# A change to a kernel

A Trainium2 kernel in raw Bass. Each change is traced through the code before it is run; then its result is given, and at the end why.

## The inputs

From the reference program:

~~~python
D_MODEL = 1024
BATCH = 1
SEQ = 512
DEPTH = 1
D_CONV = D_MODEL // 2
CONV_W = 3
D_RWKV = D_MODEL // 2
HEAD_SIZE = 64
N_HEADS = D_RWKV // HEAD_SIZE
DECAY_LORA = 64
ICLR_LORA = 64
GATE_LORA = 128
GN_EPS = 64e-5
D_FF = 2816
RMS_EPS = 1e-6
COLS_A = 3 * D_CONV
COLS_B = 3 * D_RWKV + DECAY_LORA + ICLR_LORA + GATE_LORA
COLS_G = 2 * D_MODEL
COLS_IN = COLS_A + COLS_B + COLS_G
SPLIT_B = [D_RWKV, 2 * D_RWKV, 3 * D_RWKV, 3 * D_RWKV + DECAY_LORA, 3 * D_RWKV + DECAY_LORA + ICLR_LORA]
_first_inputs = first_inputs
_narrow_inputs = first_inputs
DEPTH_2 = 2
GRID_W = 64
MIX_WIDTH = 2 * D_MODEL
FOURIER_WIDTH = MIX_WIDTH // 2
N_FOURIER_GROUPS = 4
FOURIER_GROUP = FOURIER_WIDTH // N_FOURIER_GROUPS
ATTN_WIDTH = MIX_WIDTH - FOURIER_WIDTH
HEAD_DIM = 128
N_Q_HEADS = ATTN_WIDTH // HEAD_DIM
N_KV_HEADS = 2
Q_PER_KV = N_Q_HEADS // N_KV_HEADS
KV_WIDTH = N_KV_HEADS * HEAD_DIM
Q_BLOCK = 128
ROPE_THETA = 10000.0
ROPE_AXIS_DIM = HEAD_DIM // 2
N_RNN_BLOCKS = 16
def setup_inputs(seed=0):
    out = dict(first_inputs(seed))
    for name, value in second_inputs(seed + 1).items():
        if name != "x":
            out[name + "_2"] = value
    return out
def setup_inputs(seed=0):
    import zlib
    import numpy as np
    out = dict(_drawn_inputs(seed))
    spreads = {}
    factors = {'even_norm_2': 8.0,
     'even_w_in_2': 5.885,
     'fourier_w_2': 5.977,
     'q_gain_2': 8.0,
     'k_gain_2': 8.0,
     'even_w_out_2': 5.898,
     'odd_norm_2': 64.0,
     'odd_w_in_2': 26.776,
     'conv_w_2': 27.6,
     'conv_b_2': 64.0,
     'gate_a_w_2': 64.0,
     'gate_a_b_2': 64.0,
     'gate_x_w_2': 60.144,
     'gate_x_b_2': 64.0,
     'rglru_lambda_2': 64.0,
     'odd_w_out_2': 26.592,
     'final_norm_2': 8.091}
    for name, (base, spread) in spreads.items():
        noise = np.random.default_rng([zlib.crc32(name.encode()), seed]).standard_normal(out[name].shape)
        drawn = base * np.exp(spread * noise) if base else spread * noise
        out[name] = __import__('jax').numpy.asarray(drawn.astype(out[name].dtype))
    for name, factor in factors.items():
        out[name] = (out[name] * factor).astype(out[name].dtype)
    return out
~~~

## The kernel

This version passes the check below. Parts that the changes do not touch are left out, as marked.

~~~python
from contextlib import ExitStack
import concourse.bass as bass
from concourse import mybir
ACT = mybir.ActivationFunctionType
ALU = mybir.AluOpType
AX_X = mybir.AxisListType.X
F32 = mybir.dt.float32
FR = mybir.dt.float32r
I32 = mybir.dt.int32
I8 = mybir.dt.int8
P = 128
T = 512
D = 1024
KD = D // P
KF = 2816 // P
BLK = 8
HEADS, HS = 8, 64
NJ = HEADS * HS // P
CH = 128
NCH = T // CH
LEVELS = 7
QT = T // P
NRB = 16
INV_SQRT_E = 0.6065306597126334
COLS = {}
_at = 0
for _name, _n in (
    ("ffn1_norm", 8), ("mix_norm", 8), ("ffn2_norm", 8), ("final_norm", 8), ("even_norm_2", 8),
    ("odd_norm_2", 8), ("final_norm_2", 8), ("conv_w", 12), ("mu_b", 14), ("w0", 4), ("a0", 4),
    ("k_k", 4), ("k_a", 4), ("r_k", 4), ("ln_x_w", 4), ("ln_x_b", 4), ("q_gain_2", 1), ("k_gain_2", 1),
    ("conv_w_2", 64), ("conv_b_2", 16), ("gate_a_b_2", 32), ("gate_x_b_2", 32), ("rglru_lambda_2", 32),
    ("eps_rms", 1), ("eps_gn", 1),
):
    COLS[_name] = _at
    _at += _n
NCOLS = _at
N_UP, N_DOWN = 2 * KF, KF
N_MIX, N_CONV, N_GATES, N_MERGE, N_WO = 14, 12, 16, 8, 8
K0, R0, V0 = 2, 6, 10
GATES = 4
N_PAIR, N_QK, N_HALF, N_RNN = 16, 10, 8, 32
NBLOCKS = 2 * (N_UP + N_DOWN) + N_MIX + N_CONV + N_GATES + N_MERGE + N_WO + N_PAIR + N_QK + 2 + 8 + 2 * N_HALF + N_RNN + 16
def col(par, name, i=0, n=1):
    return par[:, bass.ds(COLS[name] + i, n)]
def tile(buf, i):
    return buf[:, bass.ds(i, 1), :].rearrange("p a t -> p (a t)")
class Chain:
    def __init__(self, eng, sem):
        self.eng, self.sem, self.base, self.k, self.at = eng, sem, 0, 0, None
    def link(self, ins):
        ins.then_inc(self.sem, 1)
        self.k += 1
        self.eng.wait_ge(self.sem, self.base + self.k if self.at is None else self.at + (self.base + self.k))
    def enter(self, i, per):
        self.base, self.k, self.per, self.at = self.base + self.k, 0, per, i * per
    def leave(self, trips):
        assert self.k == self.per, (self.k, self.per)
        self.base, self.k, self.at = self.base + trips * self.per, 0, None
def program(nc, gate_store, xT, wstream, params, mats, masks, lora, gup, rope, dft_c, dft_s, fw, fw_mid, rgates, outT):
    with ExitStack() as ctx:
        def sb(name, shape, dt=F32, on=ctx):
            return on.enter_context(nc.sbuf_tensor(name, shape, dt))
        def sem(name):
            return ctx.enter_context(nc.semaphore(name))
        ps = ctx.enter_context(nc.psum_tensor("ps", [P, 8, T], F32))
        x = sb("x", [P, KD, T])
        w_raw = sb("w_raw", [P, 2, BLK * P])
        w_hi = sb("w_hi", [P, 2, BLK * P], FR)
        w_lo = sb("w_lo", [P, 2, BLK * P], FR)
        par = sb("par", [P, NCOLS])
        mat = sb("mat", [P, 4, P])
        ones, bones, ident, perm = (mat[:, k, :] for k in range(4))
        lev8 = sb("lev8", [P, LEVELS, 2, P], I8)
        tri8 = sb("tri8", [P, 4, P], I8)
        sq = sb("sq", [P, 2, T])
        root = sb("root", [P, 1, T])
        rinv = sb("rinv", [P, 1, T])
        tmp = sb("tmp", [P, 2, T])
        h_hi = sb("h_hi", [P, KD, T], FR)
        h_lo = sb("h_lo", [P, KD, T], FR)
        with ExitStack() as a:
            hid_hi = sb("hid_hi", [P, KF, T], FR, a)
            hid_lo = sb("hid_lo", [P, KF, T], FR, a)
            gate_s = sb("gate_s", [P, 2, T], F32, a)
            hid_t = sb("hid_t", [P, 2, T], F32, a)
            m32 = sb("m32", [P, (LEVELS * 2 + 4) * P], I32, a)
        with ExitStack() as a:
            scores = sb("scores", [P, HEADS, 4, P], F32, a)
            xx = sb("xx", [P, HEADS, 2, P], F32, a)
            t1 = sb("t1", [P, HEADS, P], F32, a)
            ar = sb("ar", [P, NJ, 2, CH], F32, a)
# ... lines 92 to 168 left out
        nrm = {q: sem(f"norm_{q}") for q in ("x", "sq", "acc", "ss", "root", "hi", "h")}
        def x_at(k):
            return KD * (k - 1 if k < 5 else k)
        def h_at(k):
            return KD * (k if k < 3 else k - 1)
# ... lines 174 to 192 left out
        first = {}
# ... lines 194 to 221 left out
            def split(s):
                nc.gpsimd.tensor_scalar(w_hi[:, s, :], w_raw[:, s, :], 1.0, 0.0, ALU.mult, ALU.add).then_inc(w_hi_done, 1)
            def rest(s):
                nc.gpsimd.tensor_tensor(w_lo[:, s, :], w_raw[:, s, :], w_hi[:, s, :].bitcast(F32), ALU.subtract
                                        ).then_inc(w_split, 1)
# ... lines 227 to 240 left out
        def _(pe):
            mm = nc.tensor.matmul
            def mm3(out, s, k, hi, lo, start, stop, n=P):
                w = slice(k * n, (k + 1) * n)
                mm(out, w_hi[:, s, w], hi, start=start, stop=False)
                mm(out, w_hi[:, s, w], lo, start=False, stop=False)
                return mm(out, w_lo[:, s, w], hi, start=False, stop=stop)
            def dense(n, s, bank, hi, lo):
                pe.wait_ge(w_split, n + 1)
                for k in range(BLK):
                    last = mm3(ps[:, bank, :], s, k, hi[:, k, :], lo[:, k, :], k == 0, k == BLK - 1)
                last.then_inc(w_done, 1)
            def sum_squares(k):
                pe.wait_ge(nrm["acc"], (KD - 1) * (k + 1))
                mm(ps[:, 7, :], ones, root[:, 0, :], start=True, stop=True).then_inc(nrm["ss"], 1)
            def dense_first(k, n):
                pe.wait_ge(w_split, n + 1)
                for m in range(KD):
                    pe.wait_ge(nrm["h"], h_at(k) + m + 1)
                    last = mm3(ps[:, 0, :], 0, m, h_hi[:, m, :], h_lo[:, m, :], m == 0, m == KD - 1)
                last.then_inc(w_done, 1)
            def residual(name, nk, hi, lo, ready, base=0):
                def step(n, s, k, start, stop):
                    pe.wait_ge(ready, k + (base + 1))
                    pe.wait_ge(w_split, n + 1)
                    for m in range(KD):
                        last = mm3(ps[:, m, :], s, m, tile(hi, k), tile(lo, k), start, stop)
                    last.then_inc(w_done, 1)
                f = first[name]
                for k in range(2):
                    step(f + k, k, k, k == 0, False)
                with pe.Fori(0, nk // 2 - 2) as i:
                    for s in range(2):
                        step(2 * i + (f + 2 + s), s, 2 * i + (2 + s), False, False)
                for k in range(nk - 2, nk):
                    pe.wait_ge(ready, k + (base + 1))
                    pe.wait_ge(w_split, f + k + 1)
                for m in range(KD):
                    for k in range(nk - 2, nk):
                        last = mm3(ps[:, m, :], k % 2, m, hi[:, k, :], lo[:, k, :], False, k == nk - 1)
                        if m == KD - 1:
                            last.then_inc(w_done, 1)
                    if m < KD - 1:
                        last.then_inc(s_bank, 1)
            def ffn_up(k, name):
                q = ffn[k]
                f = first[name]
                dense_first(2 * k, f)
                dense(f + 1, 1, 1, h_hi, h_lo)
                sum_squares(2 * k)
                for s in range(2, 4):
                    dense(f + s, s % 2, s, h_hi, h_lo)
                with pe.Fori(0, KF // 2 - 1) as i:
                    for s in range(4):
                        pe.wait_ge(q["u"] if s % 2 else q["g"], 2 * i + (s // 2 + 1))
                        dense(4 * i + (f + 4 + s), s % 2, s, h_hi, h_lo)
# ... lines 297 to 330 left out
            def dense_part(n, s, bank, half):
                if half == 0:
                    pe.wait_ge(w_split, n + 1)
                for k in range(4 * half, 4 * half + 4):
                    last = mm3(ps[:, bank, :], s, k, h_hi[:, k, :], h_lo[:, k, :], k == 0, k == BLK - 1)
                if half == 1:
                    last.then_inc(w_done, 1)
# ... lines 338 to 426 left out
            for j in range(NJ):
                pe.wait_ge(po["sq"], j + 1)
                pe.wait_ge(po["yc"], NJ)
                mm(ps[:, j, :], bones, kk[:, j, :], start=True, stop=True).then_inc(po["var"], 1)
# ... lines 431 to 436 left out
            def merge_a(n, s):
                pe.wait_ge(w_split, n + 1)
                for k in range(NJ):
                    mm3(ps[:, 4 * s, :], s, k, ya_hi[:, k, :], ya_lo[:, k, :], k == 0, k == NJ - 1)
            def merge_b(s, ready=None):
                for k in range(NJ):
                    if ready is not None:
                        pe.wait_ge(ready, k + 1)
                    last = mm3(ps[:, 4 * s + 1, :], s, NJ + k, yb_hi[:, k, :], yb_lo[:, k, :], k == 0, k == NJ - 1)
                last.then_inc(w_done, 1)
            def merge(n, s):
                merge_a(n, s)
                merge_b(s)
            pe.wait_ge(po["root"], NJ)
            pe.wait_ge(po["rkv"], NJ)
            pe.wait_ge(po["ya"], NJ)
            for s in range(2):
                merge_a(f + s, s)
            for s in range(2):
                merge_b(s, po["done"])
            with pe.Fori(0, 3) as i:
                for s in range(2):
                    pe.wait_ge(po["mg_t"], 2 * i + (s + 1))
                    merge(2 * i + (f + 2 + s), s)
            pe.wait_ge(po["mg_t"], KD)
            residual("wo", KD, mg_hi, mg_lo, po["mg"])
            ffn_up(1, "up1")
            pe.wait_ge(ffn[1]["u"], KF)
            residual("down1", KF, hid_hi, hid_lo, ffn[1]["hid"])
            sum_squares(3)
            def pairs(name, ls, gs, behind_norm):
                f = first[name]
                if behind_norm:
                    dense_first(4, f)
                    dense(f + 1, 1, 1, h_hi, h_lo)
                    sum_squares(4)
                for s in range(2 if behind_norm else 0, 4):
                    dense(f + s, s % 2, s, h_hi, h_lo)
                with pe.Fori(0, 3) as i:
                    for s in range(4):
                        pe.wait_ge(gs if s % 2 else ls, 2 * i + (s // 2 + 1))
                        dense(4 * i + (f + 4 + s), s % 2, s, h_hi, h_lo)
            pairs("pair0", ev["l0"], ev["g0"], True)
            pe.wait_ge(ev["l0"], KD)
            pe.wait_ge(ev["r0"], KD)
            pe.wait_ge(ev["loaded"], 64)
            def channels(g):
                for t in range(QT):
                    if g >= 1:
                        pe.wait_ge(ev["chan"], QT * (g - 1) + t + 1)
                    for k in range(2):
                        last = mm(ps[:, t, 0:257], left[:, 2 * g + k, t * P:(t + 1) * P], dftc[:, k, :],
                                  start=(k == 0), stop=(k == 1))
                    last.then_inc(ev["chmm"], 1)
            def tokens(g):
                pe.wait_ge(ev["chan"], QT * (g + 1))
                if g >= 1:
                    pe.wait_ge(ev["fmix"], g)
                for part in range(2):
                    for t in range(QT):
                        last = mm(ps[:, 4, :], chan[:, t, P * part:P * part + P], dfts[:, part * QT + t, :],
                                  start=(part == 0 and t == 0), stop=(part == 1 and t == QT - 1))
                last.then_inc(ev["sqmm"], 1)
            def mixed(g):
                pe.wait_ge(ev["fmix"], g + 1)
                for e in range(2):
                    if g >= 1:
                        pe.wait_ge(ev["t"], 2 * g - 1 + e)
                    mm(ps[:, 6 + e, :], fws[:, (2 * g) * 2 + e, :], fmix[:, g, 0:T], start=True, stop=False)
                    mm(ps[:, 6 + e, :], fws[:, (2 * g + 1) * 2 + e, :], fmix[:, g, T:0:-1], start=False, stop=False)
                    mm(ps[:, 6 + e, :], fw128[0:4, 2 * g + e, :], ymid[0:4, :], start=False, stop=True
                       ).then_inc(ev["fwmm"], 1)
# ... lines 509 to 522 left out
            residual("eo0", KD, z_hi, z_lo, ev["z"])
            pe.wait_ge(nrm["x"], x_at(5))
            f = first["qk"]
            def project(n, s):
                if type(n) is not int or n >= 2:
                    pe.wait_ge(at["raw"], n - 1)
                dense(n + f, s, s, h_hi, h_lo)
            def sum_head(u):
                pe.wait_ge(at["sq"], u + 1)
                if type(u) is not int or u >= 1:
                    pe.wait_ge(at["root"], u)
                mm(ps[:, 2, :], ones, sq[:, 0, :], start=True, stop=True).then_inc(at["ssmm"], 1)
            def swap_halves(u, s):
                pe.wait_ge(at["qn"], u + 1)
                if type(u) is not int or u >= 1:
                    pe.wait_ge(at["qk"], u)
                mm(ps[:, 3, :], perm, qn[:, s, :], start=True, stop=True).then_inc(at["rot"], 1)
# ... lines 540 to 568 left out
            def score(v, g):
                pe.wait_ge(at["qr"], v + 1)
                if type(v) is not int or v >= 1:
                    pe.wait_ge(at["exp"], QT * v)
                for t in range(QT):
                    mm(ps[:, 4 + t, :], qr[:, g, t * P:(t + 1) * P], left[:, g, :], start=True, stop=True).then_inc(at["smm"], 1)
            def head_gate(v, s):
                if type(v) is not int or v >= 1:
                    pe.wait_ge(at["ag"], v)
                dense(v + first["ag"], s, 3, h_hi, h_lo)
            def turn(v, g):
                for t in range(QT):
                    pe.wait_ge(at["prob"], QT * v + (t + 1))
                    if type(v) is not int or QT * v + t >= 2:
                        pe.wait_ge(at["pt"], QT * v + (t - 1))
                    for k in range(QT):
                        last = nc.tensor.transpose(ps[:, t % 2, k * P:(k + 1) * P], prob[:, g, t, k * P:(k + 1) * P], ident)
                    last.then_inc(at["tr"], 1)
            def weigh(v, g):
                pe.wait_ge(at["pt"], QT * v + QT)
                if type(v) is not int or v >= 1:
                    pe.wait_ge(at["t"], v)
                for t in range(QT):
                    last = mm(ps[:, 2, :], vt[:, t, g * P:(g + 1) * P], probT[:, t, :], start=(t == 0), stop=(t == QT - 1))
                last.then_inc(at["pv"], 1)
            def head(v, g):
                score(v, g)
                head_gate(v, g)
                turn(v - 1, 1 - g)
                weigh(v - 1, 1 - g)
# ... lines 599 to 611 left out
            def gates(b, s):
                pe.wait_ge(rg[f"w{s}"], 8 * b + (16 - 8 * s))
                pe.wait_ge(rg["xc"], b + 1)
                if type(b) is not int or b >= 1:
                    pe.wait_ge(rg["ri"], 4 * b)
                for k in range(4):
                    last = mm(ps[:, 4 + k, :], rg_w[:, s, k, :], xc[:, s, :], start=True, stop=True)
                last.then_inc(rg["gmm"], 1)
# ... lines 620 to 623 left out
            dense(f + 3, 1, 3, h_hi, h_lo)
            pe.wait_ge(nrm["root"], 6)
            gates(0, 0)
            pe.wait_ge(rg["x"], 1)
# ... lines 628 to 649 left out
        def _(act):
            A = nc.scalar.activation
            own = Chain(act, a_chain)
            def norm(k, where, g=None):
                def x_stands(m):
                    if k > 0:
                        act.wait_ge(nrm["x"], x_at(k) + m + 1)
                    elif m % 2 == 0:
                        act.wait_ge(s_x[m // 2], 16)
                        act.wait_ge(s_par, 16)
                if where == "h":
                    for m in range(KD):
                        x_stands(m)
                        A(h_hi[:, m, :], x[:, m, :], ACT.Copy, scale=col(par, g, m)).then_inc(nrm["hi"], 1)
                for m in range(KD):
                    if where != "h":
                        x_stands(m)
                    if m >= 2:
                        act.wait_ge(nrm["acc"], (KD - 1) * k + max(1, m - 2))
                    A(sq[:, m % 2, :], x[:, m, :], ACT.Square).then_inc(nrm["sq"], 1)
                act.wait_ge(nrm["ss"], k + 1)
                A(root[:, 0, :], ps[:, 7, :], ACT.Sqrt, bias=col(par, "eps_rms"), scale=1.0 / D).then_inc(nrm["root"], 1)
            def ffn_up(k, name):
                q = ffn[k]
                with act.Fori(0, KF // 2) as i:
                    for s in range(2):
                        act.wait_ge(q["g"], 2 * i + (s + 1))
                        A(gate_s[:, s, :], gate_s[:, s, :], ACT.Silu).then_inc(q["silu"], 1)
                        act.wait_ge(q["t"], 2 * i + (s + 1))
                        act.sem_inc(s_act_pass, 1)
                        nc.scalar.copy(tile(hid_hi, 2 * i + s), hid_t[:, s, :]).then_inc(q["hi"], 1)
            norm(0, "h", "ffn1_norm")
            ffn_up(0, "up0")
            act.wait_ge(w_done, first["mix"])
            act.dma_start(lora_s, lora).then_inc(mx_s["small_loaded"], 16)
            act.dma_start(gup_s, gup).then_inc(mx_s["small_loaded"], 16)
            norm(1, "h", "mix_norm")
            act.wait_ge(mx_s["mix"], 2)
            A(sq[0:64, 0, :], mix[0:64, 0, :], ACT.Tanh).then_inc(mx_s["lora_in"], 1)
            nc.scalar.copy(tmp[64:128, 0, :], mix[64:128, 0, :]).then_inc(mx_s["lora_in"], 1)
            A(sq[:, 1, :], mix[:, 1, :], ACT.Sigmoid).then_inc(mx_s["lora_in"], 1)
            for n in range(4 * NJ):
                kind, j = n // NJ, n % NJ
                act.wait_ge(mx_s["lora_mm"], n + 1)
                bank = ps[:, 2 + n % 6, :]
                if kind == 0:
                    A(wd[:, j, :], bank, ACT.Sigmoid, bias=col(par, "w0", j)).then_inc(mx_s["lora_ev"], 1)
                elif kind == 1:
                    A(bb[:, j, :], bank, ACT.Sigmoid, bias=col(par, "a0", j)).then_inc(mx_s["lora_ev"], 1)
                elif kind == 2:
                    A(kroot[:, j, :], bank, ACT.Sqrt).then_inc(mx_s["lora_ev"], 1)
                else:
                    nc.scalar.copy(gg[:, j, :], bank).then_inc(mx_s["lora_ev"], 1)
            act.wait_ge(mx_s["lora_ev"], NJ)
            for j in range(NJ):
                A(wd[:, j, :], wd[:, j, :], ACT.Exp, scale=-INV_SQRT_E).then_inc(mx_s["kk_w"], 1)
            def chunk_inputs(c):
                if type(c) is not int or c >= 1:
                    act.wait_ge(rw["umm"], c)
                nc.scalar.copy(root[:, 0, :].rearrange("p (j t) -> p j t", j=NJ),
                               mix[:, V0:V0 + NJ, bass.ds(c * CH, CH)]).then_inc(rw["vc"], 1)
                if type(c) is int and c == 0:
                    act.wait_ge(mx_s["ya"], NJ)
                for h in range(HEADS):
                    for z in range(2):
                        last = nc.scalar.copy(xx[:, h, z, :], ident)
                last.then_inc(rw["reset"], 1)
            def gate_tile(c, n):
                act.wait_ge(mx_s["gd"], GATES * c + (n + 1))
                A(mix[:, n % 2, :], mix[:, n % 2, :], ACT.Sigmoid).then_inc(mx_s["gsig"], 1)
                act.wait_ge(mx_s["gsig"], GATES * c + (n + 1))
                act.dma_start(gate_store[bass.ds(GATES * c + n, 1)].rearrange("a p t -> p (a t)"), mix[:, n % 2, :]
                              ).then_inc(mx_s[f"spilled_{n % 2}"], 16)
            def chunk(c, follows=True):
# ... lines 724 to 737 left out
                act.wait_ge(rw["umm"], c + 1)
                nc.scalar.copy(sq[:, 1, :], ps[:, 0, :]).then_inc(rw["u"], 1)
                gate_tile(c, 1)
                if follows:
                    chunk_inputs(c + 1)
                gate_tile(c, 2)
                if not follows:
                    for j in range(NJ):
                        act.wait_ge(po["yc"], j + 1)
                        A(kk[:, j, :], wd[:, j, :], ACT.Square).then_inc(po["sq"], 1)
                gate_tile(c, 3)
            chunk_inputs(0)
# ... lines 750 to 760 left out
            for j in range(NJ):
                act.wait_ge(po["var"], j + 1)
                A(bb[:, j, :], ps[:, j, :], ACT.Sqrt, bias=col(par, "eps_gn"), scale=1.0 / HS).then_inc(po["root"], 1)
            for j in range(NJ):
                act.wait_ge(po["t"], j + 1)
                nc.scalar.copy(yb_hi[:, j, :], wd[:, j, :]).then_inc(po["hi"], 1)
            def merge(m, s, more):
                act.wait_ge(po["mg_t"], m + 1)
                act.sem_inc(s_act_pass, 1)
                nc.scalar.copy(tile(mg_hi, m), mt[:, s, 1, :]).then_inc(po["mg_hi"], 1)
                if more:
                    act.dma_start(sga[:, s], gate_store[bass.ds(2 * m + 4, 2)].rearrange("a p t -> p a t")
                                  ).then_inc(mx_s[f"refilled_{s}"], 16)
            with act.Fori(0, KD // 2 - 1) as i:
                for s in range(2):
                    merge(2 * i + s, s, True)
            for s in range(2):
                merge(KD - 2 + s, s, False)
            norm(2, "h", "ffn2_norm")
            ffn_up(1, "up1")
            act.wait_ge(w_done, first["pair0"])
            act.dma_start(dftc[:], dft_c).then_inc(ev["loaded"], 16)
            act.dma_start(dfts[:], dft_s).then_inc(ev["loaded"], 16)
            act.dma_start(fws[:], fw).then_inc(ev["loaded"], 16)
            act.dma_start(fw128[0:4], fw_mid).then_inc(ev["loaded"], 16)
            norm(3, "x")
            norm(4, "h", "even_norm_2")
            def pairs(gs, rs):
                with act.Fori(0, 4) as i:
                    for s in range(2):
                        act.wait_ge(gs, 2 * i + (s + 1))
                        act.sem_inc(s_act_pass, 1)
                        A(tile(right, 2 * i + s), tile(right, 2 * i + s), ACT.Silu).then_inc(rs, 1)
            pairs(ev["g0"], ev["r0"])
            for g in range(4):
                for t in range(QT):
                    act.wait_ge(ev["chmm"], QT * g + t + 1)
                    if g >= 1:
                        act.wait_ge(ev["sqmm"], g)
                    nc.scalar.copy(mid[:, t, g:g + 1], ps[:, t, 256:257]).then_inc(ev["mid"], 1)
                    nc.scalar.copy(chan[:, t, :], ps[:, t, 0:256]).then_inc(ev["chan"], 1)
            for g in range(4):
                for e in range(2):
                    act.wait_ge(ev["t"], 2 * g + e + 1)
                    nc.scalar.copy(z_hi[:, 2 * g + e, :], tmp[:, e, :]).then_inc(ev["hi"], 1)
            act.wait_ge(w_done, first["qk"])
            act.dma_start(rope_s[:], rope).then_inc(at["rope"], 16)
            def square_head(u):
                if type(u) is not int or u >= 1:
                    act.wait_ge(at["ssmm"], u)
                act.wait_ge(at["raw"], u + 1)
                act.sem_inc(s_act_pass, 1)
                A(sq[:, 0, :], tile(left, u), ACT.Square).then_inc(at["sq"], 1)
            def root_head(u):
                act.wait_ge(at["ssmm"], u + 1)
                if type(u) is not int or u >= 1:
                    act.wait_ge(at["qn"], u)
                A(root[:, 0, :], ps[:, 2, :], ACT.Sqrt, bias=col(par, "eps_rms"), scale=1.0 / P).then_inc(at["root"], 1)
            square_head(0)
            with act.Fori(0, 9) as i:
# ... lines 821 to 823 left out
            def copy_turned(v):
                if type(v) is not int or v >= 1:
                    act.wait_ge(at["pv"], v)
                for t in range(QT):
                    act.wait_ge(at["tr"], QT * v + (t + 1))
                    nc.scalar.copy(probT[:, :, t * P:(t + 1) * P], ps[:, t % 2, :].rearrange("p (k t) -> p k t", k=QT)
                                   ).then_inc(at["pt"], 1)
            def z_part(v):
                act.wait_ge(at["t"], v + 1)
                act.sem_inc(s_act_pass, 1)
                nc.scalar.copy(tile(z_hi, v), tmp[:, 1, :]).then_inc(at["hi"], 1)
            def exps(v, g):
                if type(v) is not int or v >= 2:
                    act.wait_ge(at["tr"], QT * v - QT)
                for t in range(QT):
                    act.wait_ge(at["max"], QT * v + (t + 1))
                    A(prob[:, g, t, :], ps[:, 4 + t, :], ACT.Exp, bias=mx[:, 16 * g + t:16 * g + t + 1], scale=P ** -0.5,
                      accum_out=mx[:, 16 * g + 4 + t:16 * g + 5 + t]).then_inc(at["exp"], 1)
            def silu(v, g):
                act.wait_ge(at["ag"], v + 1)
                A(right[:, g, :], right[:, g, :], ACT.Silu).then_inc(at["silu"], 1)
            def head(v, g):
                exps(v, g)
                copy_turned(v - 1)
                z_part(v - 1)
                silu(v, g)
# ... lines 850 to 863 left out
            def block_gates(b, s, acquire):
                act.wait_ge(rg["gmm"], b + 1)
                if acquire:
                    act.wait_ge(rg["y"], b - 1)
                for k in range(4):
                    name, d = ("gate_a_b_2", "gate_x_b_2")[k % 2], k // 2
                    A(ri[:, s, k, :], ps[:, 4 + k, :], ACT.Sigmoid, bias=col(par, name, b + 16 * d)).then_inc(rg["ri"], 1)
                act.dma_start(rg_w[:, s], rgates[bass.ds(b + 2, 1)].rearrange("a p k q -> p (a k) q")
                              ).then_inc(rg[f"w{s}"], 16)
            def pair_maps(b):
                for s in range(2):
                    act.wait_ge(rg["nla"], 2 * b + 2 * (s + 1))
                    for d in range(2):
                        A(aa[:, s, d, :], ri[:, s, 2 * d, :], ACT.Exp, scale=-1.0).then_inc(rg["a"], 1)
                    for d in range(2):
                        A(th[:, s, d, :], ri[:, s, 2 * d, :], ACT.Tanh).then_inc(rg["th"], 1)
                act.wait_ge(rg["th"], 2 * b + 4)
                for s in range(2):
                    for d in range(2):
                        A(ri[:, s, 2 * d, :], aa[:, s, d, :], ACT.Square).then_inc(rg["a2"], 1)
                for s in range(2):
                    for d in range(2):
                        act.wait_ge(rg["w"], 2 * b + (2 * s + d + 1))
                        A(th[:, s, d, :], th[:, s, d, :], ACT.Sqrt).then_inc(rg["root"], 1)
                for s in range(2):
                    act.wait_ge(rg["g"], b + (s + 1))
                    A(sgate[:, s, :], sgate[:, s, :], ACT.Silu).then_inc(rg["sg"], 1)
            def pair_values(b):
                for s in range(2):
                    act.wait_ge(rg["t"], b + (s + 1))
                    act.sem_inc(s_act_pass, 1)
                    nc.scalar.copy(tile(y_hi, b + s), th[:, s, 1, :]).then_inc(rg["hi"], 1)
            for s in range(2):
                block_gates(s, s, False)
# ... lines 898 to 908 left out
        def _(dve):
            V = nc.vector
            own = Chain(dve, v_chain)
            def norm(k, where, g):
                if where == "h":
                    for m in range(KD):
                        dve.wait_ge(nrm["hi"], h_at(k) + m + 1)
                        rest_of_h(m, g)
                sum_up(k)
                if where != "h":
                    done = s_out_t if where == "out" else nrm["x"]
                    for m in range(KD):
                        V.scalar_tensor_tensor(out=x[:, m, :], in0=x[:, m, :], scalar=col(par, g, m),
                                               in1=rinv[:, 0, :], op0=ALU.mult, op1=ALU.mult).then_inc(done, 1)
            def rest_of_h(m, g):
                V.scalar_tensor_tensor(out=h_lo[:, m, :], in0=x[:, m, :], scalar=col(par, g, m),
                                       in1=h_hi[:, m, :].bitcast(F32), op0=ALU.mult, op1=ALU.subtract
                                       ).then_inc(nrm["h"], 1)
            def sum_up(k):
                for m in range(1, KD):
                    dve.wait_ge(nrm["sq"], KD * k + m + 1)
                    if m >= 2:
                        dve.wait_ge(nrm["acc"], (KD - 1) * k + m - 1)
                    V.tensor_tensor(root[:, 0, :], sq[:, 0, :] if m == 1 else root[:, 0, :], sq[:, m % 2, :], ALU.add
                                    ).then_inc(nrm["acc"], 1)
                dve.wait_ge(nrm["root"], k + 1)
                own.link(V.reciprocal(rinv[:, 0, :], root[:, 0, :]))
            def divided(out, bank):
                return V.tensor_tensor(out, ps[:, bank, :], rinv[:, 0, :], ALU.mult)
            def ffn_up(k, name):
                q, f = ffn[k], first[name]
                with dve.Fori(0, KF // 2) as i:
                    own.enter(i, 0)
                    for s in range(2):
                        m = 2 * i + s
                        dve.wait_ge(w_done, 4 * i + (f + 2 * s + 1))
                        divided(gate_s[:, s, :], 2 * s).then_inc(q["g"], 1)
                        dve.wait_ge(w_done, 4 * i + (f + 2 * s + 2))
                        divided(hid_t[:, s, :], 2 * s + 1).then_inc(q["u"], 1)
                        dve.wait_ge(q["u"], m + 1)
                        dve.wait_ge(q["silu"], m + 1)
                        V.tensor_tensor(hid_t[:, s, :], gate_s[:, s, :], hid_t[:, s, :], ALU.mult).then_inc(q["t"], 1)
                        dve.wait_ge(q["hi"], m + 1)
                        V.tensor_tensor(tile(hid_lo, m), hid_t[:, s, :], tile(hid_hi, m).bitcast(F32), ALU.subtract
                                        ).then_inc(q["hid"], 1)
                        dve.wait_ge(q["hid"], m + 1)
                    own.leave(0)
            BANKS = {1: 0, 2: 1, 3: 2, 5: 3, 6: 4, 7: 5}
            def add_to_x(k, until, scale, g=None):
                for m in range(KD + 1):
                    if m < KD:
                        if m < KD - 1:
                            dve.wait_ge(s_bank, (KD - 1) * BANKS[k] + m + 1)
                        else:
                            dve.wait_ge(w_done, until)
                        V.scalar_tensor_tensor(out=x[:, m, :], in0=ps[:, m, :], scalar=scale, in1=x[:, m, :],
                                               op0=ALU.mult, op1=ALU.add).then_inc(nrm["x"], 1)
                    if g is not None and m >= 1:
                        n = {6: 5}.get(k, k)
                        dve.wait_ge(nrm["hi"], h_at(n) + m)
                        rest_of_h(m - 1, g)
            dve.wait_ge(s_par, 16)
            for q in range(4):
                dve.wait_ge(s_x[q], 16)
            norm(0, "h", "ffn1_norm")
            dve.wait_ge(s_masks, 16)
            V.tensor_copy(lev8[:].rearrange("p a b c -> p (a b c)"), m32[:, 0:LEVELS * 2 * P])
            own.link(V.tensor_copy(tri8[:].rearrange("p a b -> p (a b)"), m32[:, LEVELS * 2 * P:]))
            ffn_up(0, "up0")
            add_to_x(1, first["mix"], 0.5, "mix_norm")
            sum_up(1)
            own.link(V.memset(padc[:, :, 0:2], 0.0))
            own.link(V.memset(padm[:, :, 0:1], 0.0))
            f = first["mix"]
            with dve.Fori(0, N_MIX // 2) as i:
                own.enter(i, 4)
                for s in range(2):
                    dve.wait_ge(w_done, 2 * i + (f + s + 1))
# ... lines 987 to 1032 left out
            def gate_tile(c, n, bank):
                if type(c) is not int or c >= 1 or n >= 2:
                    dve.wait_ge(mx_s[f"spilled_{n % 2}"], 32 * c + 16 * (n // 2))
                dve.wait_ge(w_done, GATES * c + (first["gates"] + n + 1))
                divided(mix[:, n % 2, :], bank).then_inc(mx_s["gd"], 1)
# ... lines 1038 to 1119 left out
            for j in range(NJ + 1):
                if j < NJ:
                    dve.wait_ge(po["root"], j + 1)
                    own.link(V.reciprocal(bb[:, j, :], bb[:, j, :]))
                    own.link(V.tensor_tensor(wd[:, j, :], wd[:, j, :], bb[:, j, :], ALU.mult))
# ... lines 1125 to 1128 left out
                if j >= 1:
                    dve.wait_ge(po["hi"], j)
                    V.tensor_tensor(yb_lo[:, j - 1, :], wd[:, j - 1, :], yb_hi[:, j - 1, :].bitcast(F32), ALU.subtract
                                    ).then_inc(po["done"], 1)
            dve.wait_ge(po["done"], NJ)
            f = first["merge"]
            with dve.Fori(0, KD // 2) as i:
                own.enter(i, 4)
                for s in range(2):
                    dve.wait_ge(mx_s[f"refilled_{s}"], 16 * i + 16)
                    dve.wait_ge(w_done, 2 * i + (f + s + 1))
                    own.link(V.tensor_tensor(mt[:, s, 0, :], sga[:, s, 0, :], ps[:, 4 * s, :], ALU.mult))
                    own.link(V.tensor_tensor(mt[:, s, 1, :], sga[:, s, 1, :], ps[:, 4 * s + 1, :], ALU.mult))
                    V.tensor_tensor(mt[:, s, 1, :], mt[:, s, 0, :], mt[:, s, 1, :], ALU.add).then_inc(po["mg_t"], 1)
                    dve.wait_ge(po["mg_hi"], 2 * i + (s + 1))
                    V.tensor_tensor(tile(mg_lo, 2 * i + s), mt[:, s, 1, :], tile(mg_hi, 2 * i + s).bitcast(F32),
                                    ALU.subtract).then_inc(po["mg"], 1)
            own.leave(KD // 2)
            add_to_x(2, first["up1"], 1.0, "ffn2_norm")
            sum_up(2)
            ffn_up(1, "up1")
            add_to_x(3, first["pair0"], 0.5)
            norm(3, "x", "final_norm")
            norm(4, "h", "even_norm_2")
            def pairs(name, ls, gs):
                f = first[name]
                with dve.Fori(0, 4) as i:
                    for s in range(2):
                        dve.wait_ge(w_done, 4 * i + (f + 2 * s + 1))
                        divided(tile(left, 2 * i + s), 2 * s).then_inc(ls, 1)
                        dve.wait_ge(w_done, 4 * i + (f + 2 * s + 2))
                        divided(tile(right, 2 * i + s), 2 * s + 1).then_inc(gs, 1)
            pairs("pair0", ev["l0"], ev["g0"])
            for g in range(4):
                dve.wait_ge(ev["sqmm"], g + 1)
                V.tensor_copy(fmix[:, g, T:T + 1], ps[:, 4, 0:1])
                V.tensor_copy(fmix[:, g, 0:T], ps[:, 4, :]).then_inc(ev["fmix"], 1)
            dve.wait_ge(ev["midmm"], 1)
            V.tensor_copy(ymid[0:4, :], ps[0:4, 5, :]).then_inc(ev["ymid"], 1)
            for g in range(4):
                for e in range(2):
                    m = 2 * g + e
                    dve.wait_ge(ev["fwmm"], m + 1)
                    if m == 0:
                        dve.wait_ge(ev["r0"], KD)
                    if g >= 1:
                        dve.wait_ge(ev["z"], m - 1)
                    V.tensor_tensor(tmp[:, e, :], ps[:, 6 + e, :], right[:, m, :], ALU.mult).then_inc(ev["t"], 1)
                    dve.wait_ge(ev["hi"], m + 1)
                    V.tensor_tensor(z_lo[:, m, :], tmp[:, e, :], z_hi[:, m, :].bitcast(F32), ALU.subtract).then_inc(ev["z"], 1)
            add_to_x(5, first["qk"], 1.0)
            f = first["qk"]
            def raw_head(n, s):
                dve.wait_ge(w_done, n + (f + 1))
                divided(tile(left, n), s).then_inc(at["raw"], 1)
            def scale_head(u, s, gain):
                dve.wait_ge(at["root"], u + 1)
                own.link(V.reciprocal(sq[:, 1, :], root[:, 0, :]))
                V.scalar_tensor_tensor(out=qn[:, s, :], in0=tile(left, u), scalar=gain, in1=sq[:, 1, :],
                                       op0=ALU.mult, op1=ALU.mult).then_inc(at["qn"], 1)
            def rotate(u, s):
                dve.wait_ge(at["rot"], u + 1)
                own.link(V.tensor_tensor(tmp[:, 0, :], ps[:, 3, :], rope_s[:, 1, :], ALU.mult))
                own.link(V.tensor_tensor(qn[:, s, :], qn[:, s, :], rope_s[:, 0, :], ALU.mult))
                V.tensor_tensor(tile(left, u), qn[:, s, :], tmp[:, 0, :], ALU.add).then_inc(at["qk"], 1)
                dve.wait_ge(at["qk"], u + 1)
            k_gain, q_gain = col(par, "k_gain_2"), col(par, "q_gain_2")
# ... lines 1196 to 1213 left out
            rotate(8, 0)
            dve.wait_ge(ev["col"], 1)
            own.link(V.tensor_copy(mx[:, 32:36], ps[:, 4, ::P]))
            rotate(9, 1)
# ... lines 1218 to 1220 left out
            def fix_head(v, g):
                if type(v) is not int or v >= 2:
                    dve.wait_ge(at["smm"], QT * v - QT)
                V.tensor_scalar(qr[:, g, :], tile(left, v + 2), 1.0, None, ALU.mult).then_inc(at["qr"], 1)
# ... lines 1225 to 1238 left out
            def gate(v, g):
                dve.wait_ge(w_done, v + (first["ag"] + 1))
                divided(right[:, g, :], 3).then_inc(at["ag"], 1)
            def z_part(v, g):
                dve.wait_ge(at["pv"], v + 1)
                dve.wait_ge(at["silu"], v + 1)
                V.tensor_tensor(tmp[:, 1, :], ps[:, 2, :], right[:, g, :], ALU.mult).then_inc(at["t"], 1)
                dve.wait_ge(at["hi"], v + 1)
                V.tensor_tensor(tile(z_lo, v), tmp[:, 1, :], tile(z_hi, v).bitcast(F32), ALU.subtract
                                ).then_inc(at["z"], 1)
                dve.wait_ge(at["z"], v + 1)
            def head(v, g, follows=True):
                soften(v, g, follows)
                gate(v, g)
                z_part(v - 1, 1 - g)
# ... lines 1254 to 1300 left out
            def gate(n, b, s):
                dve.wait_ge(w_done, n + (s + 3))
                divided(sgate[:, s, :], 2 + s).then_inc(rg["g"], 1)
            def rates(b, s):
                dve.wait_ge(rg["ri"], 4 * b + 4)
                for d in range(2):
                    V.tensor_scalar(ri[:, s, 2 * d, :], ri[:, s, 2 * d, :], lam[:, 5, bass.ds(b + 16 * d, 1)], None, ALU.mult
                                    ).then_inc(rg["nla"], 1)
                    own.link(V.tensor_tensor(ri[:, s, 2 * d + 1, :], ri[:, s, 2 * d + 1, :], xc[:, s, :], ALU.mult))
# ... lines 1310 to 1330 left out
            def rests(b):
                for s in range(2):
                    dve.wait_ge(rg["hi"], b + (s + 1))
                    V.tensor_tensor(tile(y_lo, b + s), th[:, s, 1, :], tile(y_hi, b + s).bitcast(F32), ALU.subtract
                                    ).then_inc(rg["z"], 1)
# ... lines 1336 to 1355 left out
MIX_ORDER = [12, 13, 4, 5, 6, 7, 0, 1, 2, 3, 8, 9, 10, 11]
def weight_stream(w):
    import numpy as np
    def by_output(m, cols):
        k = m.shape[0] // 128
        return m[:, cols].reshape(k, 128, -1, 128).transpose(2, 1, 0, 3)
    def by_input(m):
        return m.reshape(m.shape[0] // 128, 128, 8, 128)
    def turns(*parts):
        return np.stack(parts, 1).reshape(-1, 128, 8, 128)
# ... lines 1366 to 1395 left out
def constants():
    import numpy as np
    f = np.float32
    bones = np.kron(np.eye(2), np.ones((64, 64)))
    perm = np.zeros((128, 128))
    for half in (0, 64):
        for i in range(32):
            perm[half + i + 32, half + i] = -1.0
            perm[half + i, half + i + 32] = 1.0
    mats = np.stack([np.ones((128, 128)), bones, np.eye(128), perm], 1).astype(f)
    r, q = np.arange(128)[:, None], np.arange(128)[None, :]
    levels = []
    for l in range(7):
        low = (r // (2 << l) == q // (2 << l)) & (r // (1 << l) > q // (1 << l))
        levels += [low, low.T]
    tri = [r < q, r <= q, r < q, r <= q]
    masks = np.stack(levels + tri, 1).reshape(128, -1).astype(np.int32)
    inv = (f(10000.0) ** (-np.arange(0, 64, 2, dtype=f) / f(64))).astype(f)
    t = np.arange(512)
    ang = np.stack([(t // 64).astype(f)[:, None] * inv, (t % 64).astype(f)[:, None] * inv])
    full = np.concatenate([ang[0].T, ang[0].T, ang[1].T, ang[1].T])
    rope = np.stack([np.cos(full.astype(np.float64)), np.sin(full.astype(np.float64))], 1).astype(f)
    ch = 2 * np.pi * np.outer(np.arange(256), np.arange(256)) / 256
    sq = 2 * np.pi * np.outer(np.arange(512), np.arange(512)) / 512
    dft_c = np.concatenate([np.cos(ch[:, :128]), -np.sin(ch[:, :128]), np.cos(ch[:, 128:129])], 1) / 16.0
    dft_s = np.concatenate([np.cos(sq), np.sin(sq)], 0) / np.sqrt(512.0)
    dft_c = dft_c.reshape(2, 128, 257).transpose(1, 0, 2).astype(f)
    dft_s = dft_s.reshape(8, 128, 512).transpose(1, 0, 2).astype(f)
    return mats, masks, rope, dft_c, dft_s
def kernel(**inputs):
    import numpy as np
    import concourse.bacc as bacc
    from concourse.bass_utils import run_bass_kernel_spmd
    w = {k: np.asarray(v) for k, v in inputs.items()}
    par = np.zeros((NCOLS, 128), np.float32)
    for name, at in COLS.items():
        if name in w:
            v = w[name].reshape(-1, 128)
            par[at:at + v.shape[0]] = v[MIX_ORDER] if name == "mu_b" else v
    par[COLS["eps_rms"]], par[COLS["eps_gn"]] = 1e-6, 64e-5
    mats, masks, rope, dft_c, dft_s = constants()
    gates = np.stack([w["gate_a_w_2"][0, 0], w["gate_x_w_2"][0, 0], w["gate_a_w_2"][0, 1], w["gate_x_w_2"][0, 1]])
    gates = gates.transpose(1, 2, 0, 3)
    gates = np.concatenate([gates, gates[:2]])
    f4 = w["fourier_w_2"][0]
    mirror = np.zeros((4, 128, 256), np.float32)
    mirror[:, 1:] = f4[:, :128:-1]
    fw = np.stack([f4[:, :128], mirror], 1).reshape(4, 2, 128, 2, 128).transpose(2, 0, 1, 3, 4).reshape(128, 16, 128)
    fw_mid = np.zeros((4, 4, 256), np.float32)
    for g in range(4):
        fw_mid[g, g] = f4[g, 128]
    fw_mid = fw_mid.reshape(4, 8, 128)
# ... lines 1448 to 1465 left out
    for name, a in arrays.items():
        feed[name] = np.ascontiguousarray(a)
        aps.append(nc.dram_tensor(name, a.shape, mb.dt.from_np(a.dtype), kind="ExternalInput").ap())
    aps.append(nc.dram_tensor("outT", (128, 8, 512), mb.dt.float32, kind="ExternalOutput").ap())
    gate_store = nc.dram_tensor("gate_store", (N_GATES, 128, 512), mb.dt.float32, kind="Internal").ap()
# ... lines 1471 to 1474 left out
~~~

## The check

Each version is built for the chip and then run in the instruction-level simulator with its race detector on. The run must end, and the outputs must be finite and agree with the reference within bounds. A version can fail by a data race, a semaphore race, a deadlock, NaN or inf, wrong values, a read of memory that it has not written, or a refusal by the build. The simulator fills memory that was never written with NaN and refuses most reads of bytes that still belong to an earlier tile.

## Change 1, to the kernel above

~~~diff
--- before.py
+++ after.py
@@ -18,6 +18,7 @@
 NJ = HEADS * HS // P
 CH = 128
 NCH = T // CH
+EPS_RMS, EPS_GN = 1e-6, 64e-5
 LEVELS = 7
 QT = T // P
 NRB = 16
@@ -76,6 +77,8 @@
         root = sb("root", [P, 1, T])
         rinv = sb("rinv", [P, 1, T])
         tmp = sb("tmp", [P, 2, T])
+        gain2 = sb("gain2", [P, KD])
+        eps2 = sb("eps2", [P, 1])
         h_hi = sb("h_hi", [P, KD, T], FR)
         h_lo = sb("h_lo", [P, KD, T], FR)
         with ExitStack() as a:
@@ -463,13 +466,14 @@
             ffn_up(1, "up1")
             pe.wait_ge(ffn[1]["u"], KF)
             residual("down1", KF, hid_hi, hid_lo, ffn[1]["hid"])
-            sum_squares(3)
             def pairs(name, ls, gs, behind_norm):
                 f = first[name]
                 if behind_norm:
                     dense_first(4, f)
+                    sum_squares(3)
                     dense(f + 1, 1, 1, h_hi, h_lo)
-                    sum_squares(4)
+                    pe.wait_ge(nrm["acc"], (KD - 1) * 5)
+                    mm(ps[:, 6, :], ones, tmp[:, 1, :], start=True, stop=True).then_inc(nrm["ss"], 1)
                 for s in range(2 if behind_norm else 0, 4):
                     dense(f + s, s % 2, s, h_hi, h_lo)
                 with pe.Fori(0, 3) as i:
@@ -669,6 +673,20 @@
                     A(sq[:, m % 2, :], x[:, m, :], ACT.Square).then_inc(nrm["sq"], 1)
                 act.wait_ge(nrm["ss"], k + 1)
                 A(root[:, 0, :], ps[:, 7, :], ACT.Sqrt, bias=col(par, "eps_rms"), scale=1.0 / D).then_inc(nrm["root"], 1)
+            def two_norms():
+                for m in range(KD):
+                    act.wait_ge(nrm["x"], x_at(3) + m + 1)
+                    A(h_hi[:, m, :], x[:, m, :], ACT.Copy, scale=gain2[:, m:m + 1]).then_inc(nrm["hi"], 1)
+                for k in (3, 4):
+                    for m in range(KD):
+                        if k == 4 or m >= 2:
+                            act.wait_ge(nrm["acc"], (KD - 1) * k + (max(1, m - 2) if m >= 2 else m - 1))
+                        A(sq[:, m % 2, :], x[:, m, :], ACT.Square, scale=1.0 if k == 3 else col(par, "final_norm", m)
+                          ).then_inc(nrm["sq"], 1)
+                act.wait_ge(nrm["ss"], 4)
+                A(tmp[:, 0, :], ps[:, 7, :], ACT.Sqrt, bias=col(par, "eps_rms"), scale=1.0 / D).then_inc(nrm["root"], 1)
+                act.wait_ge(nrm["ss"], 5)
+                A(root[:, 0, :], ps[:, 6, :], ACT.Sqrt, bias=eps2[:], scale=1.0 / D).then_inc(nrm["root"], 1)
             def ffn_up(k, name):
                 q = ffn[k]
                 with act.Fori(0, KF // 2) as i:
@@ -783,8 +801,7 @@
             act.dma_start(dfts[:], dft_s).then_inc(ev["loaded"], 16)
             act.dma_start(fws[:], fw).then_inc(ev["loaded"], 16)
             act.dma_start(fw128[0:4], fw_mid).then_inc(ev["loaded"], 16)
-            norm(3, "x")
-            norm(4, "h", "even_norm_2")
+            two_norms()
             def pairs(gs, rs):
                 with act.Fori(0, 4) as i:
                     for s in range(2):
@@ -921,18 +938,40 @@
                         V.scalar_tensor_tensor(out=x[:, m, :], in0=x[:, m, :], scalar=col(par, g, m),
                                                in1=rinv[:, 0, :], op0=ALU.mult, op1=ALU.mult).then_inc(done, 1)
             def rest_of_h(m, g):
-                V.scalar_tensor_tensor(out=h_lo[:, m, :], in0=x[:, m, :], scalar=col(par, g, m),
+                V.scalar_tensor_tensor(out=h_lo[:, m, :], in0=x[:, m, :],
+                                       scalar=gain2[:, m:m + 1] if g == "gain2" else col(par, g, m),
                                        in1=h_hi[:, m, :].bitcast(F32), op0=ALU.mult, op1=ALU.subtract
                                        ).then_inc(nrm["h"], 1)
             def sum_up(k):
+                sum_tiles(k)
+                dve.wait_ge(nrm["root"], k + 1)
+                own.link(V.reciprocal(rinv[:, 0, :], root[:, 0, :]))
+            def sum_tiles(k):
                 for m in range(1, KD):
                     dve.wait_ge(nrm["sq"], KD * k + m + 1)
                     if m >= 2:
                         dve.wait_ge(nrm["acc"], (KD - 1) * k + m - 1)
                     V.tensor_tensor(root[:, 0, :], sq[:, 0, :] if m == 1 else root[:, 0, :], sq[:, m % 2, :], ALU.add
                                     ).then_inc(nrm["acc"], 1)
-                dve.wait_ge(nrm["root"], k + 1)
+            def sum_both():
+                sum_tiles(3)
+                dve.wait_ge(nrm["acc"], (KD - 1) * 4)
+                dve.wait_ge(nrm["sq"], KD * 4 + 1)
+                own.link(V.scalar_tensor_tensor(out=tmp[:, 1, :], in0=root[:, 0, :], scalar=EPS_RMS, in1=sq[:, 0, :],
+                                                op0=ALU.mult, op1=ALU.add))
+                for m in range(1, KD):
+                    dve.wait_ge(nrm["sq"], KD * 4 + m + 1)
+                    dve.wait_ge(nrm["acc"], (KD - 1) * 4 + m - 1)
+                    V.tensor_tensor(tmp[:, 1, :], tmp[:, 1, :], sq[:, m % 2, :], ALU.add).then_inc(nrm["acc"], 1)
+                dve.wait_ge(nrm["root"], 5)
                 own.link(V.reciprocal(rinv[:, 0, :], root[:, 0, :]))
+            def finish_norm_3():
+                dve.wait_ge(nrm["root"], 4)
+                own.link(V.reciprocal(tmp[:, 0, :], tmp[:, 0, :]))
+                for m in range(KD):
+                    V.scalar_tensor_tensor(out=x[:, m, :], in0=x[:, m, :], scalar=col(par, "final_norm", m),
+                                           in1=tmp[:, 0, :], op0=ALU.mult, op1=ALU.mult).then_inc(nrm["x"], 1)
+                dve.wait_ge(nrm["x"], x_at(4) + KD)
             def divided(out, bank):
                 return V.tensor_tensor(out, ps[:, bank, :], rinv[:, 0, :], ALU.mult)
             def ffn_up(k, name):
@@ -964,13 +1003,15 @@
                         V.scalar_tensor_tensor(out=x[:, m, :], in0=ps[:, m, :], scalar=scale, in1=x[:, m, :],
                                                op0=ALU.mult, op1=ALU.add).then_inc(nrm["x"], 1)
                     if g is not None and m >= 1:
-                        n = {6: 5}.get(k, k)
+                        n = {3: 4, 6: 5}.get(k, k)
                         dve.wait_ge(nrm["hi"], h_at(n) + m)
                         rest_of_h(m - 1, g)
             dve.wait_ge(s_par, 16)
             for q in range(4):
                 dve.wait_ge(s_x[q], 16)
             norm(0, "h", "ffn1_norm")
+            V.tensor_tensor(gain2[:], col(par, "final_norm", 0, KD), col(par, "even_norm_2", 0, KD), ALU.mult)
+            own.link(V.tensor_tensor(eps2[:], col(par, "eps_rms"), col(par, "eps_rms"), ALU.mult))
             dve.wait_ge(s_masks, 16)
             V.tensor_copy(lev8[:].rearrange("p a b c -> p (a b c)"), m32[:, 0:LEVELS * 2 * P])
             own.link(V.tensor_copy(tri8[:].rearrange("p a b -> p (a b)"), m32[:, LEVELS * 2 * P:]))
@@ -1147,9 +1188,8 @@
             add_to_x(2, first["up1"], 1.0, "ffn2_norm")
             sum_up(2)
             ffn_up(1, "up1")
-            add_to_x(3, first["pair0"], 0.5)
-            norm(3, "x", "final_norm")
-            norm(4, "h", "even_norm_2")
+            add_to_x(3, first["pair0"], 0.5, "gain2")
+            sum_both()
             def pairs(name, ls, gs):
                 f = first[name]
                 with dve.Fori(0, 4) as i:
@@ -1159,6 +1199,7 @@
                         dve.wait_ge(w_done, 4 * i + (f + 2 * s + 2))
                         divided(tile(right, 2 * i + s), 2 * s + 1).then_inc(gs, 1)
             pairs("pair0", ev["l0"], ev["g0"])
+            finish_norm_3()
             for g in range(4):
                 dve.wait_ge(ev["sqmm"], g + 1)
                 V.tensor_copy(fmix[:, g, T:T + 1], ps[:, 4, 0:1])
@@ -1432,7 +1473,7 @@
         if name in w:
             v = w[name].reshape(-1, 128)
             par[at:at + v.shape[0]] = v[MIX_ORDER] if name == "mu_b" else v
-    par[COLS["eps_rms"]], par[COLS["eps_gn"]] = 1e-6, 64e-5
+    par[COLS["eps_rms"]], par[COLS["eps_gn"]] = EPS_RMS, EPS_GN
     mats, masks, rope, dft_c, dft_s = constants()
     gates = np.stack([w["gate_a_w_2"][0, 0], w["gate_x_w_2"][0, 0], w["gate_a_w_2"][0, 1], w["gate_x_w_2"][0, 1]])
     gates = gates.transpose(1, 2, 0, 3)
~~~

### Trace

1. Hunks, in order.
   - Module constants `EPS_RMS, EPS_GN`.
   - New SBUF tensors `gain2 [P,8]` and `eps2 [P,1]`.
   - PE: `sum_squares(3)` moves behind `dense_first(4, f)`. The fifth sum becomes a matmul of `tmp[:, 1, :]` into bank 6.
   - ACT: `two_norms` replaces `norm(3)` and `norm(4)`. It touches `h_hi`, `sq`, `tmp[0]`, `root`, banks 7 and 6, and `nrm` x, hi, acc, sq, ss, root.
   - DVE helpers: `rest_of_h` can take `gain2`; `sum_up` is split; `sum_both` and `finish_norm_3` are new.
   - `add_to_x` maps 3 to 4 for `h_at`.
   - DVE computes `gain2` and `eps2` after norm 0.
   - DVE call order: `add_to_x(3, ..., "gain2")`, `sum_both`, pairs, `finish_norm_3`.
   - Host: `par` takes the constants.

2. Algebra. The old y is x·gf/sqrt(S3/D+e). Norm 4 then divides y·ge by sqrt(mean(y²)+e). Multiplying through by sqrt(S3/D+e) gives h = x·gf·ge / sqrt((S4 + e·S3)/D + e²), where S4 sums (x·gf)².
   - The code starts `tmp[1] = root*EPS_RMS + sq[0]` and adds seven more squares taken with `scale=col(par, "final_norm", m)`. The ones matmul sums partitions, and Sqrt uses `bias=eps2[:], scale=1.0 / D`.
   - `root` holds the full per-partition S3 partial at that moment, and `eps2` is e². `gain2` is gf·ge. The formula matches.

3. New operands. `gain2` and `eps2` are written by DVE after `dve.wait_ge(s_par, 16)`. The `gain2` op has no increment; the next op, `eps2`, is linked. VectorE is strict FIFO by the Trainium skill's PSUM page, and eps2's completion is awaited. ACT first reads them after `nrm["x"]` reaches 17, which DVE raises far later. `[P,1]` pointer scale and bias are legal for ACTIVATE, and the immediate in `scalar_tensor_tensor` has the form of the 0.5 already used. The ones matmul has two fp32 SBUF operands.

4. Counts for x and h. x_at(3)=16, so ACT waits 17..24, raised by `add_to_x(3)`. h_at(4)=24, so `rest_of_h(m-1)` waits hi 24+m, giving 25..32, and ACT raises exactly eight.
   - Is DVE's read of the x tile it just wrote ordered? ACT's hi for tile m comes only after x 17+m, so hi covers the write's completion.
   - `dense_first(4)` waits h 25..32, which are raised in this loop. Are old readers of h_hi finished? ACT has passed `w_done >= first["pair0"]`, after all up1 matmuls. DVE writes h_lo only behind hi, hence behind that as well.

5. `sq` slots, with base 21 for k=3.
   - m=2 and 3 wait acc 22, m=4 waits 23, m=7 waits 26. Each is the count after the previous reader of that slot.
   - k=4, base 28: m=0 waits 27, and sum m=6 was the last to read slot 0. m=1 waits 28, and sum m=7 read slot 1.
   - m=2 waits 29. Slot 0 was read by the linked `scalar_tensor_tensor`, which raises no acc. It is awaited on `v_chain` before the m=1 add that makes 29, so that read is covered. m=3 waits 29 and slot 1 was read by that add. m=4 waits 30, and m=7 waits 33 for the m=5 add. No overlap.

6. DVE side. `sum_tiles(3)` ends at acc 28. `sum_both` waits acc 28 and sq 33, writes `tmp[1]` with a link, then m=1 waits sq 34 and acc 28, m=2 waits acc 29, and m=7 waits sq 40 and acc 34, ending at 35. PE's wait is (KD-1)*5=35. The next norm's base, 7*5, still matches.

7. `root` reuse. Readers are the PE matmul into bank 7 and the DVE scalar op. ACT overwrites root after `ss >= 5`. That PE increment follows the bank 7 matmul, whose ss 4 ACT has already awaited, and it follows acc 35, which follows the DVE read. The write is ordered. DVE then waits root 5 before making `rinv`.

8. `tmp` reuse. ACT writes `tmp[0]` from bank 7 while DVE and PE use `tmp[1]`: disjoint bytes. The printed earlier tmp use is the lora input, many waits back; chunk is partly left out. `finish_norm_3` waits root 4 (already at 5), links the in-place reciprocal, scales eight x tiles, and waits x 24+8=32. Later `tmp[:, e, :]` writes come after that wait, and `tmp[1]`'s PE reader precedes `fwmm` in PE order, where matmuls complete in order.

9. Delayed x write. Could ACT still be reading x? Squares of k=4 are covered by sq 40 and the h_hi copies by hi 32. DVE's own last `rest_of_h` is covered by h 32, then PE, then `w_done`. Next user `add_to_x(5)` raises 33..40 after the wait for 32, and PE's x_at(5)=40 agrees. No printed ACT or PE line between pairs and eo0 reads x.

10. Banks. Residual down1 fills 0..7. Bank 0 is rewritten after h 25, past add m=0 and m=1. Bank 1 is rewritten after h 32, past all eight adds. Bank 7 waits acc 28; bank 6 waits acc 35. Pair banks 0..3 are disjoint from ACT's reads of 7 and 6. `mixed` writes 6 and 7 only after `fmix`, which DVE raises after root 5, so ACT's reads are over. No collision remains.

11. Cycle check. PE dense_first needs DVE h, which needs ACT hi, which needs DVE x and `w_done = first["pair0"]`; PE has finished down1 by then. ACT's squares need only DVE acc. DVE's sums need only ACT sq. ss 4 needs dense_first and acc 28; ss 5 needs dense(f+1) and acc 35. DVE waits root 5 before consuming pair banks, and PE needs no pair evacuation before the bank 6 matmul. The last wait, x 32, is met by its own eight ops. No circle. The removed norm 4 wait on x 25..32 is not needed because squares now read unscaled x.

12. Chain. New links outside loops use static totals; `pairs` does not enter the chain, and later `enter` picks up `base + k`. The bookkeeping follows automatically.

13. Space. Common tensors come to 91,528 bytes and the FFN region to 107,520, for 199,048 plus 36, under the roughly 212,992 usable. The other regions are partly left out, so their total cannot be formed; growth is tiny.

14. Weighing. No printed line yields a fault. The riskiest access is ACT's reuse of `sq[0]` after the uncounted scalar op, closed by its `own.link` before the add that raises acc to 29. Next is the late write of x, closed by sq 40, hi 32 and the final wait for 32. Remaining doubt lies in omitted lines using tmp or depending on norm timing. The forecast is a pass.

Verdict before the run: it passes the check (chance of passing: 88 in 100).

### Result

The version passed the check.

## Why change 1 passed

A near version failed with a data race:

~~~text
PsumBankConflict: PSUM bank conflict (core 0): Activation READ(ps) and the earlier PE WRITE(ps) both use PSUM bank 7, partitions 0-31, and nothing orders them: the earlier instruction is PE instruction #5561 and engine Activation is only synchronized with PE instructions through #5536.
Prior Instruction I-2701 :  PE Matmult wait:S[norm_acc]>=28 out=[dt.float32@ps_set+3584:[[4096, 128], [1, 512]]] in=[dt.float32@root_set:[[512, 128], [1, 512]], dt.float32@mat_set:[[512, 128], [1, 128]]] start_tensor_calc=True stop_tensor_calc=True tile_size=(128, 128) tile_position=(0, 0)  update:S[norm_ss]++1
[cut]
~~~

From that version to this one:

~~~diff
--- before.py
+++ after.py
@@ -467,5 +467,4 @@
             pe.wait_ge(ffn[1]["u"], KF)
             residual("down1", KF, hid_hi, hid_lo, ffn[1]["hid"])
-            sum_squares(3)
             def pairs(name, ls, gs, behind_norm):
                 f = first[name]
~~~

The easiest place to break was the count of `nrm["ss"]`. ACT reads bank 7 for norm 3 after `act.wait_ge(nrm["ss"], 4)` and bank 6 after `act.wait_ge(nrm["ss"], 5)`. Both waits are right only if the fourth increment belongs to the one matmul that writes bank 7 here. In this version `sum_squares(3)` stands only in `pairs`, behind `dense_first(4, f)`. Increment 4 is therefore that bank 7 matmul, and increment 5 is the `tmp[:, 1, :]` matmul into bank 6.

The near version also kept `sum_squares(3)` in front of `def pairs`. That copy raised the semaphore to 4, so ACT could read bank 7 while the second copy was still to write it. The message names that pair: a PE write waiting for `S[norm_acc]>=28` with `update:S[norm_ss]++1`, and an ACT read synchronized only through #5536. From #5536 to #5561 is 25, which fits the 24 matmuls of `dense_first` and then the second copy; #5536 is likely the first copy. ACT's bank 6 wait for 5 would also have been met early, by the second copy (not run).

The message supplies the deciding rule: ACT and PE may not touch one PSUM bank in the same partitions without an order. The Trainium skill's PSUM page describes the same collision on the chip.

The trace in hindsight. The forecast was right. Step 11 decided it: "ss 4 needs dense_first and acc 28; ss 5 needs dense(f+1) and acc 35" ties each count to one matmul, and steps 7 and 10 use that order for `root` and banks 7 and 6. Step 3 rests the uncounted `gain2` write on strict FIFO together with the awaited completion of `eps2`, the next VectorE op; the simulator raised nothing, and that settles nothing about the chip. Step 8 on `tmp` and step 13 on space leaned on partly omitted lines. The pass settles those doubts for this build and the simulator.

To carry over. When a matmul that raises a counted semaphore is moved, check that the old copy is gone and that each waited count still names the matmul whose bank is read next.
